# A change to a kernel

A Trainium2 kernel in raw Bass. Each change is traced through the code before it is run; then its result is given, and at the end why.

## The inputs

From the reference program:

~~~python
D_MODEL = 1024
BATCH = 1
SEQ = 512
DEPTH = 2
GRID_W = 64
CTX_LEN = 256
N_MIXERS = 2
N_MLA_LAYERS = (DEPTH + 1) // 2
N_CONV_LAYERS = DEPTH // 2
MLA_HEADS = 8
QK_NOPE = 128
QK_ROPE = 64
QK_DIM = QK_NOPE + QK_ROPE
V_DIM = 128
Q_LORA = 384
KV_LORA = 256
ROPE_FREQS = QK_ROPE // 4
ROPE_THETA = 10000.0
ATTN_SCALE = QK_DIM ** -0.5
Q_BLOCK = 128
CONV_WIDTH = 3
N_EXPERTS = 16
EC_CAPACITY = 2
D_EXPERT = 1024
EPS = 1e-6
ADA_INIT = 0.5
kernel_name = "hybrid_mla_shortconv_ecmoe_dit"
_drawn_inputs = setup_inputs
def setup_inputs(seed: int = 0) -> dict:
    key = jax.random.key(seed)
    ks = jax.random.split(key, 24)
    def nrm(k, shape, scale):
        return jax.random.normal(k, shape, jnp.float32) * scale
    return {
        "x": nrm(ks[0], (BATCH, SEQ, D_MODEL), 1.0),
        "c": nrm(ks[1], (BATCH, D_MODEL), 1.0),
        "ctx": nrm(ks[2], (BATCH, CTX_LEN, D_MODEL), 1.0),
        "c_ctx": nrm(ks[3], (D_MODEL,), 1.0),
        "norm_mix": 1.0 + nrm(ks[4], (DEPTH, D_MODEL), 0.1),
        "norm_ffn": 1.0 + nrm(ks[5], (DEPTH, D_MODEL), 0.1),
        "ada_w": nrm(ks[6], (DEPTH, D_MODEL, 6 * D_MODEL), ADA_INIT * D_MODEL ** -0.5),
        "ada_b": nrm(ks[7], (DEPTH, 6 * D_MODEL), 0.01),
        "mla_w_in": nrm(ks[8], (N_MLA_LAYERS, D_MODEL, Q_LORA + KV_LORA + QK_ROPE), D_MODEL ** -0.5),
        "mla_q_norm": 1.0 + nrm(ks[9], (N_MLA_LAYERS, Q_LORA), 0.1),
        "mla_w_qb": nrm(ks[10], (N_MLA_LAYERS, Q_LORA, MLA_HEADS * QK_DIM), Q_LORA ** -0.5),
        "mla_kv_norm": 1.0 + nrm(ks[11], (N_MLA_LAYERS, KV_LORA), 0.1),
        "mla_w_kvb": nrm(ks[12], (N_MLA_LAYERS, KV_LORA, MLA_HEADS * (QK_NOPE + V_DIM)), KV_LORA ** -0.5),
        "mla_q_gain": 1.0 + nrm(ks[13], (N_MLA_LAYERS, QK_DIM), 0.1),
        "mla_k_gain": 1.0 + nrm(ks[14], (N_MLA_LAYERS, QK_DIM), 0.1),
        "mla_w_out": nrm(ks[15], (N_MLA_LAYERS, MLA_HEADS * V_DIM, D_MODEL), (MLA_HEADS * V_DIM) ** -0.5),
        "conv_w_in": nrm(ks[16], (N_CONV_LAYERS, D_MODEL, 3 * D_MODEL), D_MODEL ** -0.5),
        "conv_w": nrm(ks[17], (N_CONV_LAYERS, CONV_WIDTH, D_MODEL), CONV_WIDTH ** -0.5),
        "conv_w_out": nrm(ks[18], (N_CONV_LAYERS, D_MODEL, D_MODEL), D_MODEL ** -0.5),
        "router_w": nrm(ks[19], (DEPTH, D_MODEL, N_EXPERTS), D_MODEL ** -0.5),
        "exp_w_gate": nrm(ks[20], (DEPTH, N_EXPERTS, D_MODEL, D_EXPERT), D_MODEL ** -0.5),
        "exp_w_up": nrm(ks[21], (DEPTH, N_EXPERTS, D_MODEL, D_EXPERT), D_MODEL ** -0.5),
        "exp_w_down": nrm(ks[22], (DEPTH, N_EXPERTS, D_EXPERT, D_MODEL), D_EXPERT ** -0.5),
    }
def setup_inputs(seed=0):
    import zlib
    import numpy as np
    out = dict(_drawn_inputs(seed))
    spreads = {}
    factors = {'ctx': 4.267,
     'ada_b': 3.113,
     'mla_q_norm': 8.0,
     'mla_kv_norm': 5.673,
     'mla_q_gain': 8.0,
     'mla_k_gain': 8.0,
     'norm_ffn': 4.217}
    for name, (base, spread) in spreads.items():
        noise = np.random.default_rng([zlib.crc32(name.encode()), seed]).standard_normal(out[name].shape)
        drawn = base * np.exp(spread * noise) if base else spread * noise
        out[name] = __import__('jax').numpy.asarray(drawn.astype(out[name].dtype))
    for name, factor in factors.items():
        out[name] = (out[name] * factor).astype(out[name].dtype)
    return out
~~~

## The kernel

This version passes the check below. Parts that the changes do not touch are left out, as marked.

~~~python
from contextlib import ExitStack
import numpy as np
import concourse.bass as bass
from concourse import mybir
F32 = mybir.dt.float32
U32 = mybir.dt.uint32
ALU = mybir.AluOpType
ACT = mybir.ActivationFunctionType
AX = mybir.AxisListType
P = 128
BANK = 512
GRID_W = 64
ROPE_THETA = 10000.0
EPS = 1e-6
EC_CAPACITY = 2
class Chain:
    def __init__(self, eng, sem):
        self.eng, self.sem, self.n = eng, sem, 0
    def link(self, ins):
        self.n = self.n + 1
        ins.then_inc(self.sem, 1)
        self.eng.wait_ge(self.sem, self.n)
# ... lines 23 to 25 left out
def build(nc, x, c, ctx, c_ctx, norm_mix, norm_ffn, ada_w, ada_b, mla_w_in, mla_q_norm, mla_w_qb,
          mla_kv_norm, mla_w_kvb, mla_q_gain, mla_k_gain, mla_w_out, conv_w_in, conv_w, conv_w_out,
          router_w, exp_w_gate, exp_w_up, exp_w_down, ident_in, rope_in, tok_in, out):
    _, T, D = x.shape
# ... lines 30 to 44 left out
    E, FF = exp_w_gate.shape[1], exp_w_gate.shape[3]
    CAP = EC_CAPACITY * T // E
    SCALE = float(QK) ** -0.5
    HALF = D // 2
    SCR = KEYS // 2
    GROUP = 4 * BANK
# ... lines 51 to 56 left out
    with es:
        def sb(name, cols, dt=F32, rows=P):
# ... lines 59 to 64 left out
        PS = es.enter_context(nc.psum_tensor("ps", [P, 8, BANK], F32))
        def view(t, lo, *dims):
            n = int(np.prod(dims))
            v = t[:, lo:lo + n]
# ... lines 69 to 73 left out
        ident = sb("ident", P)
# ... lines 75 to 82 left out
        ada_both = sb("ada_part", 2 * BANK)
        ada_part = [ada_both[:, n * BANK:(n + 1) * BANK] for n in range(2)]
# ... lines 85 to 119 left out
        kvtoks = [view(t, lo, NT, 2 * (NOPE + VD)) for t, lo in ((R[1], 4096), (W, 12288))]
# ... lines 121 to 126 left out
        first_ada = [view(t, lo, 2 * KC, nk * P) for (t, lo), (_, nk) in zip(
# ... lines 128 to 139 left out
        mla_out = [view(R[2], h * KC * BANK, KC, BANK) for h in range(2)]
# ... lines 141 to 146 left out
        SLOT_AT = [(W, 0), (W, SLOT), (W, 2 * SLOT), (R[1], SLOT), (R[0], 0), (R[0], SLOT), (R[1], 0), (R[2], 0), (R[2], SLOT), (W, 20480),
                   (W, 16384)]
        ORDER = [[0, 1, 2, 3, 4, 5, 9, 10, 7, 6, 8], [7, 8, 0, 1, 2, 4, 3, 9, 6, 5, 10]]
        SLOTS = len(SLOT_AT)
        slot_rows = [view(t, lo, 4, FF) for t, lo in SLOT_AT]
        slot_cols = [view(t, lo, KC, HALF) for t, lo in SLOT_AT]
        CONV_SLOT = {(1, 0): 6, (2, 0): 7, (0, 0): 8, (1, 1): 0, (2, 1): 1, (0, 1): 2}
        OUT_SLOT, HT1_SLOT, SUMS_SLOT = (6, 5), 3, 4
# ... lines 155 to 165 stand in the diff
                return before
            sl = slot_of(L, n)
            return before + sum(slot_of(0, m) == sl for m in RING) + (sl in CONV_SLOT.values()) + (sl in OUT_SLOT)
        def last_use(sl):
# ... lines 170 to 175 stand in the diff
        c_sb = view(W, 20480, 2, T)
        u_pad = view(W, 21504, 2, T + 2)
        p1_sb = view(gate_ffn, 0, 2, T // 2)
        u2_sb, u3_sb, u4_sb = (view(W, lo, T // 2) for lo in (22532, 22788, 24068))
        SUMS_AT = SLOT_AT[SUMS_SLOT]
        h_sums = [view(SUMS_AT[0], SUMS_AT[1] + n * 2 * T, KC // 2, T // 2) for n in range(3)]
        w_sums = [[view(t, lo, KC // 2, P) for t, lo in at] for at in (
# ... lines 183 to 190 left out
        def product_no(u, q):
            return PRODUCTS.index((u, q)) + 1
        def halves_of(u):
# ... lines 194 to 196 left out
            lo, hi = slice(0, KC // 2), slice(KC // 2, KC)
            return w[:, lo, a:a + P], w[:, hi, a:a + P], w[:, lo, b:b + P], w[:, hi, b:b + P]
# ... lines 199 to 204 left out
        def join_no(u, step):
            return len(STEPS) * u + (EARLY_STEPS if u < 2 else STEPS).index(step) + 1
# ... lines 207 to 212 left out
        hid, y_s, pick, tok_ids, xs, xsT = (view(small, n * BANK, BANK) for n in range(6))
        hidT = hid
        aside = [(gate_mix[:, 0:BANK], gate_mix[:, BANK:D]), ada_part, (pick, tok_ids), (y_s, aff_room)]
# ... lines 216 to 220 left out
        half_in = [sem(f"half_in{n}") for n in range(3)]
        slot_in = [sem(f"slot_in{n}") for n in range(SLOTS)]
# ... lines 223 to 252 left out
        (used, half_used, xs_in0, xs_in1, xs_T, xs_mod, hid_ok, hid_T, hidT_ok,
         y_ok, spread, added) = layer_sems(
            "used", "half_used", "xs_in0_", "xs_in1_", "xs_T", "xs_mod",
# ... lines 256 to 258 left out
        WIN_CUTS = (0, 2, 4, KC)
# ... lines 260 to 264 left out
        UNIT_AT = [sum(UNITS_IN[:n]) for n in range(len(UNITS_IN))]
# ... lines 266 to 280 left out
        def quarter(rows, q):
            lo = (q // 4) * HALF + q % 4
            return rows[:, lo:lo + HALF - 3:4]
# ... lines 284 to 292 left out
        def _(sp):
            sp.dma_start(cond_rows[0:KC, :], c.rearrange("a (k p) -> (a k) p", p=P)).then_inc(cond_in, 16)
            sp.dma_start(cond_rows[KC:2 * KC, :], c_ctx.rearrange("(k p) -> k p", p=P)).then_inc(cond_in, 16)
            sp.dma_start(ident, ident_in).then_inc(cond_in, 16)
# ... lines 297 to 305 left out
            for lo, src in vecs:
                sp.dma_start(vec_rows[lo:lo + src.shape[0], :], src).then_inc(vec_in, 16)
# ... lines 308 to 311 left out
            def load_first(u):
                k0, nk = FIRST_TILES[u]
                for kind in range(2):
                    lo = kind * D + k0 * P
                    sp.dma_start(first_ada[u][:, kind * KC:(kind + 1) * KC, :], ada_w[0, :, lo:lo + nk * P].rearrange("(k p) n -> p k n", p=P)
                                 ).then_inc(first_in[u], 16)
            def load_w_in(n):
                lo, hi = WIN_CUTS[n], WIN_CUTS[n + 1]
                sp.dma_start(w_in[:, lo:hi, :], mla_w_in[0, lo * P:hi * P, :].rearrange("(k p) n -> p k n", p=P)).then_inc(win_in[n], 16)
# ... lines 321 to 329 left out
            def load_mix_bias(L):
                sp.dma_start(gate_mix, ada_b[L:L + 1, 2 * D:3 * D].to_broadcast([P, D])).then_inc(misc_in, 16)
            def load_ffn_bias(L):
                for h in range(2):
                    sp.dma_start(gate_ffn[64 * h:64 * h + 64, :],
                                  ada_b[L:L + 1, 5 * D + HALF * h:5 * D + HALF * (h + 1)].to_broadcast([64, HALF])
# ... lines 336 to 352 left out
            for h in range(2):
                sp.dma_start(rope_gain[:, h, :], (mla_q_gain, mla_k_gain)[h][:, NOPE:QK].to_broadcast([P, ROPE])).then_inc(misc_in, 16)
# ... lines 355 to 357 left out
            load_mix_bias(0)
# ... lines 359 to 366 left out
            for n in range(UNITS):
# ... lines 368 to 380 left out
                elif n == GATE_AT + 1:
                    sp.wait_ge(gate_mm, 1)
                elif n >= 2:
                    sp.wait_ge(unit_mm, n - 1)
                grp, kp = unit_of(n)
                (L, lo), (other, _) = GROUPS[grp]
                for kk in range(2):
                    rows, buf = slice((2 * kp + kk) * P, (2 * kp + kk + 1) * P), ada_buf[n % 2][:, kk, :]
                    if L == other:
                        sp.dma_start(buf, ada_w[L, rows, lo * D:lo * D + GROUP]).then_inc(unit_in[n % 2], 16)
                    else:
                        sp.dma_start(buf.rearrange("p (l n) -> p l n", l=2), ada_w[:, rows, lo * D:(lo + 1) * D].rearrange("l p n -> p l n")
                                     ).then_inc(unit_in[n % 2], 16)
            def load_chunk(L, n):
                w, half = (exp_w_gate, exp_w_up, exp_w_down)[n % 6 // 2], n % 2
# ... lines 396 to 414 stand in the diff
                n = ASIDE
                rows = (exp_w_gate, exp_w_up, exp_w_down)[n % 6 // 2][L, n // 6][n % 2 * HALF:(n % 2 + 1) * HALF, :].rearrange(
                    "(p m) n -> p m n", m=4)
                if h is None:
                    whole = (gate_mix, ada_both, small[:, 2 * BANK:4 * BANK])[m]
                    sp.dma_start(whole, rows[:, m, :]).then_inc(aside_in, 16)
                else:
                    sp.dma_start(aside[m][h], rows[:, m, h * BANK:(h + 1) * BANK]).then_inc(aside_in, 16)
# ... lines 423 to 432 left out
            for h, done in ((0, mixw_in[0]), (1, out_half_in)):
                sp.wait_ge(unit_mm, UNITS - 1 + h)
                sp.dma_start(mla_out[h], mla_w_out[0, :, h * BANK:(h + 1) * BANK].rearrange("(k p) n -> p k n", p=P)
# ... lines 436 to 439 left out
            for n in RING[2:8]:
                load_chunk(0, n)
            sp.wait_ge(mo_done[0], nth(XT - 1, 0))
            load_chunk(0, RING[8])
            sp.wait_ge(mo_done[0], 2 * XT)
            load_chunk(0, RING[9])
            load_chunk(0, RING[10])
# ... lines 447 to 454 left out
            def load_conv(m, h):
                sl = CONV_SLOT[m, h]
                sp.dma_start(slot_cols[sl], conv_w_in[0, :, m * D + h * HALF:m * D + (h + 1) * HALF].rearrange("(k p) n -> p k n", p=P)
                             ).then_inc(slot_in[sl], 16)
            for m, h in CONV_SLOT:
                sp.wait_ge(used[0], last_use(CONV_SLOT[m, h]) + 1)
                load_conv(m, h)
            def load_out(h):
                sp.dma_start(slot_cols[OUT_SLOT[h]], conv_w_out[0, :, h * HALF:(h + 1) * HALF].rearrange("(k p) n -> p k n", p=P)
                             ).then_inc(slot_in[OUT_SLOT[h]], 16)
            sp.wait_ge(used[0], last_use(OUT_SLOT[1]) + 1)
# ... lines 466 to 475 left out
            for n in range(2, 5):
                sp.wait_ge(conv_mm, product_no(7 + n, "P3"))
                load_chunk(1, RING[n])
            load_chunk(1, RING[5])
            sp.wait_ge(z_ready, 2 * KC // 2)
            load_ffn_bias(1)
            load_chunk(1, RING[6])
            load_chunk(1, RING[7])
            sp.wait_ge(mo_done[1], nth(XT - 1, 0))
            load_aside(1, 1, None)
            load_chunk(1, RING[8])
            sp.wait_ge(mo_done[1], 2 * XT)
            load_chunk(1, RING[9])
            load_chunk(1, RING[10])
# ... lines 490 to 500 left out
        def _(pe):
            mm, tr = nc.tensor.matmul, nc.tensor.transpose
            def ada_slices(bank, src, k0, first, last_k):
                for kk in range(2):
                    for g in range(4):
                        last = mm(PS[32 * g:32 * g + 32, bank, :], cond_T[:, k0 + kk, :], src[:, kk, g * BANK:(g + 1) * BANK],
# ... lines 507 to 537 left out
            def ada_collect(c):
                first = GROUPS[c][0][1]
                sums = ada_part[c % 2]
                for q in range(4):
                    cols = sums[:, q * P:(q + 1) * P] if first == 0 else quarter(sums, q)
# ... lines 543 to 550 left out
            tr(PS[:, 7, 0:2 * KC], cond_rows[0:2 * KC, :], ident[0:2 * KC, 0:2 * KC]).then_inc(setup_T, 1)
# ... lines 552 to 569 left out
            def low_rank(m, parts):
                if m in WIN_CUTS:
                    pe.wait_ge(win_in[WIN_CUTS.index(m)], 16)
# ... lines 573 to 838 left out
            def mixer_out(L):
# ... lines 840 to 859 left out
                def rows(t, h):
# ... lines 861 to 866 left out
                    for q in range(4):
                        last = tr(PS[:, 4 + h, q * P:(q + 1) * P], quarter(acc[:, t, :], 4 * h + q), ident)
                    last.then_inc(xT_ps, 1)
                def logits(t, h):
# ... lines 871 to 875 left out
                    for q in range(4):
                        k = 4 * h + q
                        last = mm(parts_at(t)[32 * q:32 * q + 32, :], router_w2[L][:, k * E:(k + 2) * E], xT[:, k * P:(k + 1) * P],
# ... lines 879 to 881 left out
                def fold_logits(t):
# ... lines 883 to 885 left out
                    mm(PS[:, 6, 2 * P:2 * P + E], lg_part, fold, start=True, stop=True).then_inc(lg_done, 1)
                def constant():
                    for q in range(4):
                        for h in range(2):
                            k = 4 * h + q
                            last = mm(PS[32 * q:32 * q + 32, 6, 3 * P:3 * P + 1], router_w2[L][:, k * E:(k + 2) * E],
                                      modv[L][1][:, 0, k, 0:1], start=h == 0, stop=h == 1)
                    last.then_inc(cst_ps, 1)
                def fold_constant():
                    pe.wait_ge(cst_ok, 3 * L + 1)
                    mm(PS[:, 6, 2 * P + E:2 * P + 2 * E], cst.to_broadcast([P, P]), fold, start=True, stop=True).then_inc(cst_ps, 1)
                def keep_clock(n):
                    for _ in range(n):
                        mm(PS[:, 2, :], ident, acc[:, 0, 0:BANK], start=True, stop=True)
                def gates_T(t):
# ... lines 901 to 903 left out
                    tr(PS[0:E, 7, 0:P], aff[:, t, :], ident).then_inc(affT_ps, 1)
# ... lines 905 to 955 left out
                    pe.wait_ge(pT_d, XT * PAIRS)
                    pe.wait_ge(unit_added, UNITS)
                    pe.wait_ge(sq, XT)
                    ada_collect(PAIRS - 1)
                    ada_collect(PAIRS)
# ... lines 961 to 1000 stand in the diff
                    for h in range(2):
                        last = mm(PS[:, 4 + 2 * (t % 2) + h, :], pick[64 * h:64 * h + 64, t * P:(t + 1) * P],
                                  y_s[64 * h:64 * h + 64, :], start=True, stop=True)
                    if t % 2:
                        last.then_inc(spread[L], 1)
                def spread_first(e, r):
# ... lines 1007 to 1010 left out
                        pe.wait_ge(added[L], XT * e + 2 * r)
                    elif L == 0:
                        pe.wait_ge(gate_rows, 2)
                    spread_tile(e, 2 * r)
# ... lines 1015 to 1021 stand in the diff
                    if e >= 1:
                        spread_first(e - 1, 0)
                        spread_tile(e - 1, 1)
                        pe.wait_ge(hid_ok[L], e)
                    halves(1, xsT, 6 * e + 2)
# ... lines 1027 to 1031 left out
                    pe.wait_ge(hid_ok[L], e + 1)
                    for q in range(4):
                        last = tr(PS[:, 3, q * P:(q + 1) * P], quarter(hid, q), ident)
                    last.then_inc(hid_T[L], 1)
                    if e >= 1:
# ... lines 1037 to 1043 stand in the diff
                for t in range(XT):
                    pe.wait_ge(added[L], XT * (E - 1) + max(t - 1, 0))
                    for h in range(2):
                        last = mm(PS[:, 4 + 2 * (t % 2) + h, :], pick[64 * h:64 * h + 64, t * P:(t + 1) * P],
                                  y_s[64 * h:64 * h + 64, :], start=True, stop=True)
# ... lines 1049 to 1051 left out
            def conv_T(t):
                for g in range(KC):
                    last = tr(PS[:, 4 * (t // 2) + g // 2, (2 * (g % 2) + t % 2) * P:(2 * (g % 2) + t % 2 + 1) * P],
                              xnc[:, t, g * P:(g + 1) * P], ident)
                    if t % 2 and g % 2:
                        last.then_inc(inT, 1)
            def conv_product(u, q):
# ... lines 1059 to 1061 left out
                lo, hi, t0, t1 = slice(0, KC // 2), slice(KC // 2, KC), slice(0, T // 2), slice(T // 2, T)
                left, right = {
                    "P1": (A11, hT1[:, lo, t0]), "P2": (A12, hT1[:, hi, t0]), "P6": (S2, T2), "P7": (A21, hT1[:, lo, t1]),
# ... lines 1065 to 1072 left out
                for k in range(KC // 2):
                    if n == 0 and k % 2 == 0:
                        pe.wait_ge(inT_d, MODULATED + KC + 4 + k + 2)
                    ins = mm(PS[:, bank_of(u, q), 0:T // 2], left[:, k, :], right[:, k, :], start=k == 0, stop=k == KC // 2 - 1)
                ins.then_inc(conv_mm, 1)
            def first_product(u):
# ... lines 1079 to 1087 stand in the diff
                conv_T(t)
            first_product(1)
            pe.wait_ge(inT_a, KC)
            conv_product(0, "P2")
            conv_product(1, "P2")
# ... lines 1093 to 1112 left out
        def _(act):
            f = nc.scalar.activation
            own = Chain(act, act_step)
# ... lines 1116 to 1119 left out
            for t in range(XT):
# ... lines 1121 to 1123 left out
                own.link(f(junk_in, rows_in[:, j, :], ACT.Square, accum_out=stat[:, j:j + 1]))
# ... lines 1125 to 1140 left out
            for j in range(CT):
                own.link(f(junk_in, rows_in[:, j, :], ACT.Square, accum_out=stat[:, j:j + 1]))
# ... lines 1143 to 1164 left out
            def square_kr(j):
                own.link(f(junk_in[:, 0:ROPE], kraw[:, j, :], ACT.Square, accum_out=stat[:, 32 + j:33 + j]))
# ... lines 1167 to 1172 left out
            def take(n, s):
# ... lines 1174 to 1176 left out
                dst = qtok[:, s, :] if s < XT else kvtoks[n % 2][:, s - XT, :]
                f(dst, PS[:, 6, 0:dst.shape[1]], ACT.Copy, scale=stat[:, r_of(s):r_of(s) + 1]).then_inc(proj_a, 1)
# ... lines 1179 to 1308 left out
            def experts(L):
                for e in range(E):
                    act.wait_ge(used[L], 6 * e + 2)
# ... lines 1312 to 1315 left out
                    if e >= 1:
                        act.wait_ge(used[L], 6 * e)
# ... lines 1318 to 1339 left out
        def _(dve):
            v = nc.vector
            own = Chain(dve, dve_step)
# ... lines 1343 to 1378 left out
            def first_mod(u):
# ... lines 1380 to 1383 left out
                v.tensor_tensor(modv[0][0][:, :, ks, :],
                                PS[:, 7, 3 * P:3 * P + 64 * nk].rearrange("p (n k r) -> p n k r", n=2, k=nk)[:, :, :, 0:2],
                                bias, ALU.add).then_inc(ada_out, 1)
                dve.wait_ge(ada_out, u + 1)
                v.scalar_tensor_tensor(out=scl[0][0][:, ks, :], in0=modv[0][0][:, 1, ks, :], scalar=1.0,
                                       in1=col(V_NM + k0, nk, 2), op0=ALU.add, op1=ALU.mult).then_inc(mod_ready, 1)
            def first_scale(u):
# ... lines 1391 to 1395 left out
                for k in range(k0, k0 + nk):
                    v.tensor_scalar(hT[:, k, CX:KEYS], hT[:, k, CX:KEYS], scl[0][0][:, k, 0:1], modv[0][0][:, 0, k, 0:1],
                                    ALU.mult, ALU.add).then_inc(inT_d, 1)
            def take_gate_rows(c):
                dve.wait_ge(misc_in, 16 * 12)
                for half in range(2):
                    row = gate_mix[:, half * BANK:(half + 1) * BANK]
                    v.tensor_tensor(row, PS[:, GATE_BANKS[c][half], :], row, ALU.add).then_inc(gate_rows, 1)
# ... lines 1404 to 1444 left out
            def lat_roots(lo, hi, n):
                dve.wait_ge(std_in, XT + 1 + n)
                v.reciprocal(stat[:, lo:hi], stat[:, lo:hi]).then_inc(lat_d, 1)
            def add_slice(k):
# ... lines 1449 to 1451 left out
                else:
                    dve.wait_ge(slice_added, k)
                    ins = v.scalar_tensor_tensor(out=ada_acc, in0=ada_slice[k % 3], scalar=cond_T[:, k, 0:1], in1=ada_acc,
                                                 op0=ALU.mult, op1=ALU.add)
                ins.then_inc(slice_added, 1)
            def add_squares(out, a, b):
                v.tensor_tensor(out, a, b, ALU.add).then_inc(lat_d, 1)
# ... lines 1459 to 1506 left out
            def take(n, s):
                dve.wait_ge(proj, 10 * n + s + 1)
                dst = qtok[:, s, :] if s < XT else kvtoks[n % 2][:, s - XT, :]
                if n == 0:
                    dve.wait_ge(lat_d, r_wait(s))
                v.tensor_scalar(dst, PS[:, 7, 0:dst.shape[1]], stat[:, r_of(s):r_of(s) + 1], None, ALU.mult).then_inc(proj_d, 1)
            def add_part(k, half):
                cols = slice(half * GROUP // 2, (half + 1) * GROUP // 2)
# ... lines 1515 to 1520 left out
                else:
                    ins = v.scalar_tensor_tensor(out=rows, in0=rows, scalar=cond_T[:, k, 0:1], in1=part_w[(k - 1) % 4][:, cols],
# ... lines 1523 to 1525 left out
            def add_gate(L, k):
# ... lines 1527 to 1531 left out
                else:
                    dve.wait_ge(gate_added, KC * L + k)
                    ins = v.scalar_tensor_tensor(out=gate_mix if L == 1 and k == KC - 1 else rows, in0=rows, scalar=cond_T[:, k, 0:1],
# ... lines 1535 to 1539 left out
            def add_unit(n):
# ... lines 1541 to 1546 left out
                else:
                    dve.wait_ge(unit_added, n)
                    ins = v.tensor_tensor(sums, PS[:, UNIT_BANK[n], :], sums, ALU.add)
# ... lines 1550 to 1552 left out
            def sum_q(n, m):
                dve.wait_ge(sq_ready, 4 * n + m + 1)
                v.tensor_reduce(smal[:, 12 + 4 * m:16 + 4 * m], sqq, AX.X, ALU.add).then_inc(ss_ready, 1)
            def turn_q(n):
                dve.wait_ge(sq_ready, 4 * n + 2)
                v.tensor_tensor(qr, qr, rope_gain[:, 0:1, :].to_broadcast([P, 8, ROPE]), ALU.mult).then_inc(qg_ready, 1)
# ... lines 1559 to 1566 left out
            def sum_k(n, m):
# ... lines 1568 to 1570 left out
                v.tensor_tensor(ss.rearrange("p (t h) -> p t h", h=2), ss.rearrange("p (t h) -> p t h", h=2),
                                stat[:, 32 + 3 * m:35 + 3 * m].unsqueeze(2).to_broadcast([P, 3, 2]), ALU.add).then_inc(ss_ready, 1)
            def scale(n):
# ... lines 1574 to 1577 left out
                v.tensor_tensor(kk, kk, smal[:, 32:44].unsqueeze(2).to_broadcast([P, 2 * NT, NOPE]), ALU.mult).then_inc(kn_ready, 1)
# ... lines 1579 to 1686 left out
            def router_part(L):
                A = scl[L][1]
                rows_v, rows_f, rows_d, slots_i, slots_v, tops, numbers = lists
                rows_m = rows_d
                top_v = [tops[:, n * CAP:(n + 1) * CAP] for n in range(2)]
                top_i = [numbers[:, n * CAP:(n + 1) * CAP].bitcast(U32) for n in range(2)]
                def add_mix(t, h):
                    cols = slice(h * HALF, (h + 1) * HALF)
# ... lines 1695 to 1700 left out
                    v.tensor_tensor(row, prod, row, ALU.add).then_inc(x_new[L], 1)
# ... lines 1702 to 1710 left out
                def gates(t):
                    dve.wait_ge(lg_done, XT * L + t + 1)
                    dve.wait_ge(r_ok, XT * L + t + 1)
                    own.link(v.scalar_tensor_tensor(out=lg, in0=PS[:, 6, 2 * P:2 * P + E], scalar=stat[:, 8 + t:9 + t], in1=lg_const,
                                                    op0=ALU.mult, op1=ALU.add))
                    v.tensor_reduce(stat[:, 16:17], lg, AX.X, ALU.min).then_inc(lg_neg, 1)
                def weigh(t):
                    dve.wait_ge(lg_exp, XT * L + t + 1)
                    own.link(v.reciprocal(stat[:, 19:20], stat[:, 17:18]))
# ... lines 1720 to 1723 left out
                def best(n, r0, r1):
# ... lines 1725 to 1727 left out
                    for r in range(r0, r1):
                        top = top_v[n][:, 8 * r:8 * r + 8]
                        own.link(v.max(top, now))
                        own.link(v.max_index(top_i[n][:, 8 * r:8 * r + 8], top, now))
                        if r < CAP // 8 - 1:
                            own.link(v.match_replace(now, top, now, -1.0))
                def pair_of(t):
                    return t.rearrange("p (a b) -> p a b", a=2)
                def twice(t):
                    return t.unsqueeze(1).to_broadcast([E, 2, CAP])
                dve.wait_ge(cst_ps, 2 * L + 1)
                v.tensor_copy(cst, PS[:, 6, 3 * P:3 * P + 1]).then_inc(cst_ok, 1)
                v.tensor_tensor(router[L], router[L], A[:, :, 0:1].to_broadcast([P, KC, E]), ALU.mult).then_inc(cst_ok, 1)
# ... lines 1741 to 1769 left out
                own.link(v.max(top_v[0][:, CAP - 8:CAP], affT[:, 0:2 * P]))
                weigh(2)
                take_xT(3)
                v.max_index(top_i[0][:, CAP - 8:CAP], top_v[0][:, CAP - 8:CAP], affT[:, 0:2 * P])
# ... lines 1774 to 1777 left out
                rev = slice(CAP - 1, None, -1)
                v.tensor_copy(rows_v[:, 0:CAP], top_v[0][:, rev])
                v.tensor_copy(rows_f[:, 0:CAP], top_i[0][:, rev])
                weigh(3)
                take_gates(3)
                best(1, 0, CAP // 8)
                late, early = top_v[1], rows_v[:, 0:CAP]
                v.tensor_scalar(pair_of(slots_i), twice(top_i[1]), float(2 * P), None, ALU.add)
                own.link(v.tensor_tensor(rows_m[:, 0:CAP], early, late, ALU.is_ge))
                v.copy_predicated(pair_of(slots_i), twice(rows_m[:, 0:CAP].bitcast(U32)), twice(rows_f[:, 0:CAP])).then_inc(slots_f, 1)
                v.tensor_tensor(pair_of(slots_v), twice(early), twice(late), ALU.max).then_inc(slots_f, 1)
                dve.wait_ge(slots_T, 2 * L + 1)
                v.tensor_scalar(row_no, PS[:, 7, 0:E], 2.0, half_no, ALU.mult, ALU.add).then_inc(slots_ready, 1)
                v.tensor_scalar(row_f, PS[:, 7, 0:E], 2.0, half_no, ALU.mult, ALU.add)
                dve.wait_ge(slots_T, 2 * L + 2)
                v.tensor_copy(gate_e, PS[:, 0, 0:E])
                if L == 1:
                    dve.wait_ge(misc_in, 16 * 14)
                    dve.wait_ge(gate_mm, 2)
                    own.link(v.tensor_tensor(gate_ffn, PS[:, GATE_BANK, :], gate_ffn, ALU.add))
                if L == 0:
                    ada_take(PAIRS - 1)
                    ada_take(PAIRS)
# ... lines 1801 to 1817 stand in the diff
                    else:
                        dve.wait_ge(spread[L], 2 * e)
                    v.tensor_scalar(pick, tok_ids, row_f[:, e:e + 1], None, ALU.is_equal).then_inc(pick_ok, 1)
                def add_rows(e, r):
                    dve.wait_ge(spread[L], 2 * e + r + 1)
                    for t in (2 * r, 2 * r + 1):
# ... lines 1824 to 1830 stand in the diff
                    dve.wait_ge(silu_ok, E * L + e + 1)
                    dve.wait_ge(used[L], 6 * e + 4)
                    if e >= 1:
                        dve.wait_ge(hid_T[L], e)
                    v.tensor_tensor(hid, hid, PS[:, 1, :], ALU.mult).then_inc(hid_ok[L], 1)
                    if e < E - 1:
                        modulate(e + 1)
                    if e >= 1:
                        add_rows(e - 1, 1)
                    elif L == 0:
                        take_gate_rows(PAIRS)
                    pick_rows(e)
                    dve.wait_ge(used[L], 6 * e + 6)
                    v.scalar_tensor_tensor(out=y_s, in0=PS[:, 2, :], scalar=gate_e[:, e:e + 1],
                                           in1=gate_ffn, op0=ALU.mult, op1=ALU.mult).then_inc(y_ok[L], 1)
            def add_last(L, t):
# ... lines 1847 to 1849 left out
                v.tensor_tensor(row, PS[:, b:b + 2, :], row, ALU.add).then_inc(added[L], 1)
            def normalize(t):
                dve.wait_ge(x_final, t + 1)
                own.link(v.reciprocal(stat[:, 8 + t:9 + t], stat[:, 8 + t:9 + t]))
# ... lines 1854 to 1856 left out
            def take_conv(half):
                for g in range(KC // 2):
                    dve.wait_ge(inT, 12 + 4 * half + g // 2 + 1)
                    v.tensor_scalar(hT1[:, g, half * T // 2:(half + 1) * T // 2],
                                    PS[:, 4 * half + g // 2, (g % 2) * T // 2:(g % 2 + 1) * T // 2],
                                    scl[1][0][:, g, 0:1], modv[1][0][:, 0, g, 0:1], ALU.mult, ALU.add).then_inc(inT_d, 1)
            def weight_sums(u):
# ... lines 1864 to 1866 left out
                dve.wait_ge(slot_in[sl], 16 * conv_loads(sl))
                if u >= 2:
                    dve.wait_ge(conv_mm, product_no(u - 2, "P3"))
                v.tensor_tensor(S1, A21, A22, ALU.add)
                own.link(v.tensor_tensor(A21, A11, A21, ALU.subtract))
                own.link(v.tensor_tensor(S2, S1, A11, ALU.subtract))
                v.tensor_tensor(S4, A12, S2, ALU.subtract).then_inc(w_summed, 1)
            def row_sums():
                T1, T2, T4 = h_sums
                lo, hi, t0, t1 = slice(0, KC // 2), slice(KC // 2, KC), slice(0, T // 2), slice(T // 2, T)
                dve.wait_ge(inT_d, MODULATED + 2 * KC + 4)
                v.tensor_tensor(T1, hT1[:, lo, t1], hT1[:, lo, t0], ALU.subtract).then_inc(h_summed, 1)
# ... lines 1879 to 1881 left out
                v.tensor_tensor(hT1[:, lo, t1], hT1[:, hi, t1], hT1[:, lo, t1], ALU.subtract).then_inc(h_summed, 1)
                dve.wait_ge(h_summed, 2)
                v.tensor_tensor(T4, hT1[:, hi, t0], T2, ALU.subtract).then_inc(h_summed, 1)
            def taps(u, half):
                n = tiles_of(u)[half]
                w3 = [vec[:, V_CONV + m * KC + n:V_CONV + m * KC + n + 1] for m in range(3)]
                own.link(v.tensor_scalar(zT[:, n, :], u_pad[:, half, 0:T], w3[0], None, ALU.mult))
                for m in (1, 2):
                    own.link(v.scalar_tensor_tensor(out=zT[:, n, :], in0=u_pad[:, half, m:T + m], scalar=w3[m], in1=zT[:, n, :],
                                                    op0=ALU.mult, op1=ALU.add))
            def join(u):
                m, (a, b) = PART[u % 3], tiles_of(u)
                t0, t1 = slice(0, T // 2), slice(T // 2, T)
                rows = [u_pad[:, n, 1:T + 1] if m == 2 else c_sb[:, n, :] for n in range(2)]
                prod = {q: PS[:, bank_of(u, q), 0:T // 2] for q in LATE}
                def c11():
                    dve.wait_ge(conv_mm, product_no(u, "P2"))
                    dve.wait_ge(p1_copied, u + 1)
                    v.tensor_tensor(rows[0][:, t0], prod["P2"], p1_sb[:, u % 2, :], ALU.add).then_inc(joined, 1)
# ... lines 1901 to 1904 left out
                v.tensor_tensor(u2_sb, prod["P6"], p1_sb[:, u % 2, :], ALU.add).then_inc(joined, 1)
# ... lines 1906 to 1909 left out
                v.tensor_tensor(u3_sb, prod["P7"], u2_sb, ALU.add).then_inc(joined, 1)
                dve.wait_ge(conv_mm, product_no(u, "P5"))
                dve.wait_ge(joined, join_no(u, "U3"))
                v.tensor_tensor(rows[1][:, t1], prod["P5"], u3_sb, ALU.add).then_inc(joined, 1)
                v.tensor_tensor(u4_sb, prod["P5"], u2_sb, ALU.add).then_inc(joined, 1)
# ... lines 1915 to 1919 left out
                v.tensor_tensor(rows[1][:, t0], prod["P4"], u3_sb, ALU.add).then_inc(joined, 1)
                if m != 1:
                    dve.wait_ge(joined, join_no(u, "C21"))
                    dst = zT[:, b, :] if m == 0 else rows[1]
                    v.tensor_tensor(dst, c_sb[:, 1, :], dst, ALU.mult)
# ... lines 1925 to 1928 left out
                v.tensor_tensor(rows[0][:, t1], prod["P3"], u4_sb, ALU.add).then_inc(joined, 1)
                if m != 1:
                    dve.wait_ge(joined, join_no(u, "C12"))
                if m == 2:
                    own.link(v.tensor_tensor(rows[0], rows[0], c_sb[:, 0, :], ALU.mult))
                elif m == 0:
# ... lines 1935 to 1946 left out
            for n in range(2):
                v.memset(u_pad[:, n, 0:1], 0.0)
                own.link(v.memset(u_pad[:, n, T + 1:T + 2], 0.0))
# ... lines 1950 to 1964 left out
        def _(pool):
            g = nc.gpsimd
            own = Chain(pool, pool_step)
            pool.wait_ge(krot_ready, 1)
            def pair(i):
# ... lines 1970 to 1975 left out
                own.link(g.tensor_tensor(t8[1], q5[:, :, :, 0, :], c8[1], ALU.mult))
                g.tensor_tensor(o5[:, :, :, 1, :], t8[0], t8[1], ALU.add).then_inc(qrot_p, 1)
                pool.wait_ge(rk_ready, i + 1)
                g.tensor_tensor(kr_s.rearrange("p t (h n) -> p t h n", h=2),
                                krot.unsqueeze(2).to_broadcast([P, NT, 2, ROPE]),
                                smal[:, 32:44].rearrange("p (t h) -> p t h", h=2).unsqueeze(3).to_broadcast([P, NT, 2, ROPE]),
                                ALU.mult).then_inc(krs_ready, 1)
            for i in range(PAIRS):
                pair(i)
            def experts(L):
                xn_half = xn_dram.rearrange("t (h d) -> (t h) d", h=2)
# ... lines 1987 to 1993 stand in the diff
                pool.wait_ge(xn_st0[L], 16 * XT // 2)
                pool.wait_ge(xn_st1[L], 16 * XT // 2)
                pool.wait_ge(slots_ready, L + 1)
                for e in range(E):
                    gather(e)
                    if e == 1:
                        pool.wait_ge(used[L], ASIDE + 1)
                        for h in range(2):
                            pool.dma_start(tok_ids[64 * h:64 * h + 64, :], tok_in[h:h + 1, :].to_broadcast([64, T])
# ... lines 2003 to 2005 left out
            for h in (1, 0):
                sl = OUT_SLOT[h]
                pool.wait_ge(slot_in[sl], 16 * (conv_loads(sl) + (sl in CONV_SLOT.values())))
# ... lines 2009 to 2021 left out
def kernel(**inputs):
# ... lines 2023 to 2026 left out
    host["ident"] = np.eye(P, dtype=np.float32)
    host["rope"] = rope_tables(host["x"].shape[1], (host["mla_q_gain"].shape[1] - P) // 4)
    host["tok"] = 2 * np.arange(host["x"].shape[1], dtype=np.float32)[None, :] + np.arange(2, dtype=np.float32)[:, None]
    arrays, args = {}, []
    for name, a in host.items():
        arrays[f"in_{name}_dram"] = a
        args.append(nc.dram_tensor(f"in_{name}_dram", a.shape, mybir.dt.from_np(a.dtype), kind="ExternalInput").ap())
    args.append(nc.dram_tensor("out_0_dram", host["x"].shape, F32, kind="ExternalOutput").ap())
# ... lines 2035 to 2037 left out
~~~

## The check

Each version is built for the chip and then run in the instruction-level simulator with its race detector on. The run must end, and the outputs must be finite and agree with the reference within bounds. A version can fail by a data race, a semaphore race, a deadlock, NaN or inf, wrong values, a read of memory that it has not written, or a refusal by the build. The simulator fills memory that was never written with NaN and refuses most reads of bytes that still belong to an earlier tile.

## Change 1, to the kernel above

~~~diff
--- before.py
+++ after.py
@@ -155,11 +155,14 @@
         CHUNKS = 6 * E
         ASIDE = 3
         RING = [n for n in range(CHUNKS) if n != ASIDE]
-        SPLIT = RING[SLOTS:SLOTS + 3]
+        PIECES = {RING[SLOTS]: 4, RING[SLOTS + 1]: 2, RING[SLOTS + 3]: 2}
+        SPLIT = sorted(PIECES)
         def slot_of(L, n):
             return ORDER[L][RING.index(n) % SLOTS]
         def place_before(n):
             return RING[RING.index(n) - SLOTS]
+        def part_used(n, piece):
+            return sum(PIECES[m] - 1 for m in SPLIT if m < n) + piece + 1
         def loads_of(L, n):
             before = RING.index(n) // SLOTS + 1
             if L == 0:
@@ -170,6 +173,7 @@
             return max(m for m in RING if slot_of(0, m) == sl)
         def conv_loads(sl):
             return 1 + sum(slot_of(0, m) == sl for m in RING)
+        FREED = {place_before(n): PIECES[n] for n in SPLIT}
         hT1 = slot_cols[HT1_SLOT]
         xnc = view(W, 16384, XT, D)
         zT = view(W, 16384, KC, T)
@@ -396,19 +400,21 @@
                 dst = slot_rows[slot_of(L, n)]
                 src = w[L, n // 6][half * HALF:(half + 1) * HALF, :].rearrange("(p m) n -> p m n", m=4)
                 if n in SPLIT:
-                    sp.dma_start(dst[:, 0:2, :], src[:, 0:2, :]).then_inc(half_in[SPLIT.index(n)], 16)
+                    step = 4 // PIECES[n]
+                    for piece in range(PIECES[n] - 1):
+                        lo = piece * step
+                        sp.wait_ge(half_used[L], part_used(n, piece))
+                        sp.dma_start(dst[:, lo:lo + step, :], src[:, lo:lo + step, :]).then_inc(half_in[SPLIT.index(n)], 16)
                     sp.wait_ge(used[L], place_before(n) + 1)
-                    sp.dma_start(dst[:, 2:4, :], src[:, 2:4, :]).then_inc(slot_in[slot_of(L, n)], 16)
+                    sp.dma_start(dst[:, 4 - step:4, :], src[:, 4 - step:4, :]).then_inc(slot_in[slot_of(L, n)], 16)
                 else:
                     sp.dma_start(dst, src).then_inc(slot_in[slot_of(L, n)], 16)
             def load_ring(L):
                 for n in RING[SLOTS:]:
-                    if n in SPLIT:
-                        sp.wait_ge(half_used[L], place_before(n) + 1)
-                    else:
-                        if L == 0 and place_before(n) == ASIDE + 1:
-                            sp.wait_ge(used[0], ASIDE + 1)
-                            load_mix_bias(1)
+                    if L == 0 and place_before(n) == ASIDE + 1:
+                        sp.wait_ge(used[0], ASIDE + 1)
+                        load_mix_bias(1)
+                    if n not in SPLIT:
                         sp.wait_ge(used[L], place_before(n) + 1)
                     load_chunk(L, n)
             def load_aside(L, m, h):
@@ -961,40 +967,41 @@
                 else:
                     gate_sum(1, gate_mix, GATE_BANK)
                 pe.wait_ge(sq, XT * (L + 1))
-                keep_clock((4, 8)[L])
+                keep_clock((7, 8)[L])
                 for n in range(2):
                     pe.wait_ge(slots_f, 2 * L + n + 1)
                     tr(PS[:, (7, 0)[n], 0:E], lists[3 + n], ident[0:E, 0:E]).then_inc(slots_T, 1)
-                keep_clock(4)
+                keep_clock((3, 4)[L])
             def experts(L):
                 def rows_T(e):
                     pe.wait_ge((xs_in0, xs_in1)[e % 2][L], 16 * (e // 2) + 16)
                     if e >= 1:
-                        pe.wait_ge(xs_mod[L], e + 1)
+                        pe.wait_ge(xs_mod[L], e + 3)
                     if e >= 2:
                         pe.wait_ge(y_ok[L], e - 1)
                     for q in range(4):
                         last = tr(PS[:, 2, q * P:(q + 1) * P], quarter(xs, q), ident)
-                    last.then_inc(xs_T[L], 1)
+                        if e == 0 or q == 3:
+                            last.then_inc(xs_T[L], 1)
                 def halves(bank, lhsT, n0):
                     for j in range(2):
                         n = n0 + j
                         sl = None if n == ASIDE else slot_of(L, n)
                         for m in range(4):
-                            if n == 0 and m % 2 == 0:
-                                pe.wait_ge(xs_mod[L], m // 2 + 1)
+                            if n == 0:
+                                pe.wait_ge(xs_mod[L], m + 1)
                             if n == ASIDE:
                                 if m == 0:
                                     pe.wait_ge(aside_in, 16 * 5 * (L + 1))
                             elif m == 0 and n in SPLIT:
-                                pe.wait_ge(half_in[SPLIT.index(n)], 16 * (L + 1))
-                            elif m == 0 or m == 2 and n in SPLIT:
+                                pe.wait_ge(half_in[SPLIT.index(n)], 16 * (PIECES[n] - 1) * (L + 1))
+                            elif m == 0 or n in SPLIT and m == 4 - 4 // PIECES[n]:
                                 pe.wait_ge(slot_in[sl], 16 * loads_of(L, n))
                             for h in range(2):
                                 last = mm(PS[64 * h:64 * h + 64, bank, :], lhsT[:, m * P + 64 * j:m * P + 64 * j + 64],
                                           aside[m][h] if n == ASIDE else slot_rows[sl][:, m, h * BANK:(h + 1) * BANK],
                                           start=j == 0 and m == 0, stop=j == 1 and m == 3)
-                            if m == 1 and n < len(SPLIT):
+                            if n in FREED and m < 3 and (m + 1) % (4 // FREED[n]) == 0:
                                 last.then_inc(half_used[L], 1)
                         last.then_inc(used[L], 1)
                 def spread_tile(e, t):
@@ -1015,7 +1022,7 @@
                 rows_T(0)
                 for e in range(E):
                     if e >= 1:
-                        pe.wait_ge(xs_mod[L], e + 2)
+                        pe.wait_ge(xs_mod[L], e + 4)
                     if e >= 1:
                         pe.wait_ge(silu_ok, E * L + e)
                     halves(0, xsT, 6 * e)
@@ -1037,7 +1044,7 @@
                         spread_tile(e - 1, 3)
                     pe.wait_ge(hidT_ok[L], e + 1)
                     if e < E - 1:
-                        pe.wait_ge(xs_mod[L], e + 3)
+                        pe.wait_ge(xs_mod[L], e + 5)
                     halves(2, hidT, 6 * e + 4)
                 pe.wait_ge(y_ok[L], E)
                 pe.wait_ge(pick_ok, E * L + E)
@@ -1079,9 +1086,14 @@
                 sl = CONV_SLOT[PART[u % 3], u // 6]
                 pe.wait_ge(slot_in[sl], 16 * conv_loads(sl))
                 conv_product(u, "P1")
+            def entry_clock(bank, n):
+                mm(PS[:, bank, 0:n], ident, y_s[:, 0:n], start=True, stop=True)
+            entry_clock(2, BANK)
             for t in (0, 1):
                 pe.wait_ge(xn_in, NT + t + 1)
                 conv_T(t)
+            entry_clock(4, BANK)
+            entry_clock(4, BANK // 2)
             first_product(0)
             for t in (2, 3):
                 pe.wait_ge(xn_in, NT + t + 1)
@@ -1801,17 +1813,22 @@
                     dve.wait_ge(mod_ready, FIRST_LOADS + 3)
             def experts(L):
                 A, B = scl[L][1], modv[L][1]
+                def modulate_first():
+                    for q in range(4):
+                        dve.wait_ge(xs_T[L], q + 1)
+                        for h in range(2):
+                            k, cols = 4 * h + q, slice(q * P + h * CAP, q * P + (h + 1) * CAP)
+                            last = v.tensor_scalar(xsT[:, cols], PS[:, 2, cols], A[:, k, 0:1], B[:, 0, k, 0:1], ALU.mult, ALU.add)
+                        last.then_inc(xs_mod[L], 1)
                 def modulate(e):
-                    dve.wait_ge(xs_T[L], e + 1)
+                    dve.wait_ge(xs_T[L], e + 4)
                     a = A[:, :, 0].rearrange("p (h q) -> p q h", h=2)
                     b = B[:, 0, :, 0].rearrange("p (h q) -> p q h", h=2)
                     rows_m = xsT.rearrange("p (q h m) -> p q h m", q=4, h=2)
                     rows_s = PS[:, 2, :].rearrange("p (q h m) -> p q h m", q=4, h=2)
-                    for part in (slice(0, 2), slice(2, 4)) if e == 0 else (slice(0, 4),):
-                        shape = [P, part.stop - part.start, 2, CAP]
-                        own.link(v.tensor_tensor(rows_m[:, part], rows_s[:, part], a[:, part, :].unsqueeze(3).to_broadcast(shape), ALU.mult))
-                        v.tensor_tensor(rows_m[:, part], rows_m[:, part], b[:, part, :].unsqueeze(3).to_broadcast(shape), ALU.add
-                                        ).then_inc(xs_mod[L], 1)
+                    shape = [P, 4, 2, CAP]
+                    own.link(v.tensor_tensor(rows_m, rows_s, a.unsqueeze(3).to_broadcast(shape), ALU.mult))
+                    v.tensor_tensor(rows_m, rows_m, b.unsqueeze(3).to_broadcast(shape), ALU.add).then_inc(xs_mod[L], 1)
                 def pick_rows(e):
                     if e == 0:
                         dve.wait_ge(tok_ok, 16 * 2 * (L + 1))
@@ -1824,7 +1841,7 @@
                         row = acc[:, t, :].rearrange("p (a b) -> p a b", a=2)
                         b = 4 + 2 * (t % 2)
                         v.tensor_tensor(row, PS[:, b:b + 2, :], row, ALU.add).then_inc(added[L], 1)
-                modulate(0)
+                modulate_first()
                 for e in range(E):
                     if e >= 1:
                         add_rows(e - 1, 0)
@@ -1987,7 +2004,7 @@
                 def gather(e):
                     s = e % 2
                     if e >= 1:
-                        pool.wait_ge(xs_T[L], e)
+                        pool.wait_ge(xs_T[L], e + 3)
                     g.indirect_dma_start(out=xs, out_offset=None, in_=xn_half,
                                          in_offset=bass.IndirectOffsetOnAxis(ap=row_no[:, e:e + 1], axis=0)
                                          ).then_inc((xs_in0, xs_in1)[s][L], 16)
~~~

### Trace

1. Hunks in order.
 - Constants: `PIECES`, `SPLIT`, `part_used` and `FREED` decide which ring chunks load in parts.
 - SP: `load_chunk` and `load_ring` touch `half_used`, `half_in`, `used`, `slot_in` and the weight slots.
 - PE: `keep_clock` counts change (bank 2). `rows_T` increments `xs_T` four times for e=0. `halves` waits and increments differently. The `xs_mod` thresholds rise by 2.
 - PE, conv entry: `entry_clock` adds matmuls into banks 2 and 4, reading `y_s`.
 - DVE: `modulate_first` replaces `modulate(0)`; `modulate` has new counts.
 - Pool: the `gather` threshold on `xs_T` changes.

2. Chunk numbers. E=16, so CHUNKS=96, and RING is 0,1,2,4,5,...,95. With SLOTS=11, RING[11]=12, RING[12]=13, RING[13]=14, RING[14]=15. So `PIECES` = {12:4, 13:2, 15:2} and SPLIT = [12,13,15]. `place_before` gives 0, 1 and 4, so FREED = {0:4, 1:2, 4:2}. SPLIT has three entries and `half_in` has three semaphores, so the indexing holds.

3. Does `half_used` count to what SP awaits? The line `if n in FREED and m < 3 and (m + 1) % (4 // FREED[n]) == 0` fires at m=0,1,2 for chunk 0, at m=1 for chunk 1 and at m=1 for chunk 4. The values are 1,2,3, then 4, then 5. `part_used(12, 0..2)` = 1,2,3; `part_used(13,0)` = 3+0+1 = 4; `part_used(15,0)` = 3+1+0+1 = 5. They agree. The m=3 matmul carries only `used`, because of `m < 3`.

4. Is each piece written after its old rows are read? Chunk 12, piece 0 writes row block m=0, awaiting value 1, which follows both h matmuls of m=0 in chunk 0. The skill's TensorE page has matmuls complete in program order, so the increment covers both. The final piece writes `dst[:, 3:4, :]` after `used` reaches 1. For 13 and 15, step=2: rows 0:2 after the half mark, rows 2:4 after `used` 2 and 5. This closes.

5. Do readers await every piece? `half_in` gets 3×16=48 per layer for chunk 12, and `16 * (PIECES[n] - 1) * (L + 1)` awaits 48, then 96. Only full totals are awaited, and layer 1's loads follow PE's layer 0 reads. The slot wait comes at m=3 for chunk 12 and at m=2 for 13 and 15. `slot_in` still gets one increment of 16 per chunk, which matches `loads_of`.

6. Could SP stall? Chunk 14 is no longer split and waits `used` >= 3. At chunk 15, `place_before` is 4, so SP waits `used[0]` >= 4 and loads the mix bias, then the split waits follow. All these values come from expert 0, whose chunks lie in the eleven preloaded slots plus the aside. No cycle appears there.

7. Counts of `xs_T` and `xs_mod`. `rows_T(0)` gives 4 and each later one adds 1, so after e the total is e+4. `modulate(e)` awaits e+4; at e=1, 5; at e=15, 19. `gather(e)` awaits e+3, the total after `rows_T(e-1)`. `modulate_first` gives `xs_mod` 4, then e+4 after `modulate(e)`. `rows_T(e)` awaits e+3 (the previous one done), `halves(0)` e+4, and the wait before `halves(2)` is e+5. All match.

8. Operands of `modulate_first`. For q, h it uses k=4h+q and columns q*128+64h. The removed form rearranged `"p (h q) -> p q h"`, which is the same k. Scalars `A[:, k, 0:1]` and `B[:, 0, k, 0:1]` are two [P,1] scalars with one PSUM tensor input, which VectorE accepts. Multiply then add is the former arithmetic. Chunk 0 reads column block m after `xs_mod` m+1, written at q=m. Values are right on this view.

9. Does the new split let two engines into one PSUM bank? PE in `rows_T(0)` runs `tr(PS[:, 2, q * P:(q + 1) * P], quarter(xs, q), ident)` for q=0..3, with `if e == 0 or q == 3: last.then_inc(xs_T[L], 1)`. No PE wait stands between q and q+1. After q=0, `xs_T`=1 and DVE passes `dve.wait_ge(xs_T[L], q + 1)`; it then reads `PS[:, 2, cols]`, columns 0:64 and 64:128, across all 128 partitions. PE is meanwhile free to write columns 128:256 of bank 2, also across all 128 partitions.

10. Is there some order that closes it? Transpose q=1 awaits nothing from DVE, and the DVE reads at q=0 await only transpose 0. The same holds between q=1 and transpose 2, and between q=2 and transpose 3. A bank is 512 fp32 columns, so all four column blocks lie in bank 2 and in the same quadrants. The skill's PSUM page says a TensorE write and a VectorE read in one bank and quadrant at once collide even at disjoint columns, with wrong data read, and that access must be guarded by bank and quadrant, not address. Before the change one `xs_T` increment followed the fourth transpose, so the read began only when bank 2 was quiet. The conflict is therefore introduced here, in layer 0 at expert 0, and again in layer 1.

11. Remaining places. `keep_clock` writes bank 2 ahead of `rows_T(0)` on the same PE queue; changing 4 to 7 and to 3 adds no new bank. Its source `ident, acc[:, 0, 0:BANK]` is unchanged.

12. `entry_clock(2, BANK)` writes bank 2 after `pe.wait_ge(y_ok[L], E)`, which covers DVE's last read of that bank and the write of `y_s`. Whether an aside load already refills `y_s` for layer 1 depends on lines left out.

13. `entry_clock(4, BANK)` runs after `xn_in` NT+2. The final spread at t=2 used banks 4 and 5, and PE's last `added` wait at t=3 covers adds 0 and 1 only. Whether DVE's add of t=2 precedes the normalized tiles 0 and 1 lies in omitted lines, so this stays a possible second bank conflict.

14. Weighing. The ring pieces, counts and operands hold. The fault met first is the unordered access to PSUM bank 2: PE transposes 1 to 3 of `rows_T(0)` against DVE's reads in `modulate_first`. No semaphore orders them on any schedule. The entry matmul in bank 4 is later and only possible. The forecast is a data race reported as a PSUM bank conflict at the first expert of layer 0.

Verdict before the run: it fails with a data race (chance of passing: 17 in 100).

### Result

The version failed with a data race.

~~~text
PsumBankConflict: PSUM bank conflict (core 0): DVE READ(ps) and the earlier PE WRITE(ps) both use PSUM bank 2, partitions 0-31, and nothing orders them: the earlier instruction is PE instruction #1175 and engine DVE is only synchronized with PE instructions through #1172.
Prior Instruction I-2269 :  PE Matmult out=[dt.float32@ps_set+1408:[[4096, 128], [1, 128]]] in=[dt.float32@ident_set:[[128, 128], [1, 128]], dt.float32@small_set+2051:[[3072, 128], [4, 128]]] start_tensor_calc=True stop_tensor_calc=True is_transpose=True tile_size=(128, 128) tile_position=(0, 0)  update:S[xs_T0]++1
Current Instruction I-7369 : DVE TensorScalarPtr wait:S[xs_T0]>=1 out=[dt.float32@small_set+2560:[[3072, 128], [1, 64]]] in=[dt.float32@ps_set+1024:[[4096, 128], [1, 64]], dt.float32@scl0f_set:[[16, 128], [1, 1]], dt.float32@mod0f_set:[[32, 128], [1, 1]]] op0=AluOpType.mult reverse0=False op1=AluOpType.add reverse1=False apply_transpose=False is_tensor_scalar_addr=False is_scalar_tensor_tensor=False is_tensor_tensor_scan=False negate_second_output=False 
~~~

## Trying a fix

Steps 9 and 10 found this. PE #1175 writes ps_set+1408, the q=3 transpose; the DVE read at ps_set+1024 is q=0, waiting xs_T0>=1 and synchronized through #1172. The DVE must await all four transposes; separate banks would rest on left-out bank users.

~~~diff
--- before.py
+++ after.py
@@ -1815,6 +1815,6 @@
                 A, B = scl[L][1], modv[L][1]
                 def modulate_first():
+                    dve.wait_ge(xs_T[L], 4)
                     for q in range(4):
-                        dve.wait_ge(xs_T[L], q + 1)
                         for h in range(2):
                             k, cols = 4 * h + q, slice(q * P + h * CAP, q * P + (h + 1) * CAP)
~~~

With xs_T at 4, transpose 3 and all before it have completed, and PE's next bank 2 write, rows_T(1), awaits xs_mod 4. Counts stay unchanged, and chunk 0 still starts per modulated quarter. No cycle appears: rows_T(0) awaits nothing from modulate_first. The risk is a second fault in the entry_clock matmuls: a layer 1 refill of y_s, or the DVE's add from bank 4, both resting on left-out lines. Chance of passing: 77 in 100.

The patched version passed the check.

The run confirms the cure in the simulator; the patched version was not run on a chip. The patch gives up the overlap of the later transposes with the modulation of the earlier quarters and keeps the four `xs_mod` increments. "must await all four" holds only while the four share a bank and PE does not wait for each read before its next transpose. That `rows_T(1)` makes PE's next bank 2 write is likely but not shown, because its call is left out. The `entry_clock` matmuls passed, but no run tested them alone.

## Why change 1 failed

The deciding rule is in both the message and the skill's PSUM page: a TensorE write and a VectorE read in one bank and quadrant must be ordered, whatever the columns.

By that page an overlap on a chip raises `PSUM_COLLISION` and can return wrong data, so a chip is exposed too; the failing version was not run on one.

The trace in hindsight. The forecast made before the first run was right, by the real cause. Steps 9 and 10 decided it, and the message shows one of the pairs that step 14 names.

Steps 12 and 13 rested on left-out lines, and 13 kept a possible bank 4 conflict open. The patched version keeps all three `entry_clock` calls unchanged and passed, so the checker found no fault there; the printed lines alone do not show what orders them.

To carry over. When one completion signal for several TensorE writes into a PSUM bank is split so that VectorE or ScalarE may start on the first part, check whether later writes still go to that bank and quadrant. Disjoint columns do not separate them; another bank, another quadrant or a wait does.
